# Sharing three of the first eight down-projection weight splits between ScalarE and VectorE at the end of the FFN up phase

A Trainium2 kernel in raw Bass, reviewed for correctness before it was run.

## The reference

~~~python
import math
import jax, jax.numpy as jnp
from jax import lax
import numpy as np
D_MODEL = 1024
BATCH = 1
SEQ = 1024
DEPTH = 1
DEC_BATCH = 1
DEC_SEQ = 32
PAST_LEN = 128
CHUNK = 64
Q_BLOCK = 128
RET_HEADS = 4
RET_DK = 128
RET_DV = 256
DA_HEADS = 4
DA_DK = 128
DA_DV = 256
D_FF = 2816
CONV_W = 3
PLE_DIM = 256
ROPE_THETA = 10000.0
EPS = 1e-6
RET_QK = RET_HEADS * RET_DK
RET_V = RET_HEADS * RET_DV
DA_QK = DA_HEADS * 2 * DA_DK
DA_V = DA_HEADS * DA_DV
IN_WIDTHS = (RET_QK, RET_QK, RET_V, RET_V, DA_QK, DA_QK, DA_V, D_MODEL, D_MODEL)
D_IN = sum(IN_WIDTHS)
SPLIT_IDX = [int(v) for v in np.cumsum(IN_WIDTHS)[:-1]]
kernel_name = 'hybrid_retention_diffattn_stream_step'
def rms_norm(x, g=None):
    xf = x.astype(jnp.float32)
    y = xf * lax.rsqrt(jnp.mean(xf * xf, axis=-1, keepdims=True) + EPS)
    if g is not None:
        y = y * g.astype(jnp.float32)
    return y.astype(x.dtype)
def rope(x, pos):
    d = x.shape[-1]
    inv = ROPE_THETA ** (-jnp.arange(0, d, 2, dtype=jnp.float32) / d)
    ang = pos.astype(jnp.float32)[:, None] * inv[None, :]
    ang = jnp.concatenate([ang, ang], axis=-1)
    shape = (1, pos.shape[0]) + (1,) * (x.ndim - 3) + (d,)
    cos = jnp.cos(ang).reshape(shape)
    sin = jnp.sin(ang).reshape(shape)
    xf = x.astype(jnp.float32)
    rot = jnp.concatenate([-xf[..., d // 2:], xf[..., :d // 2]], axis=-1)
    return (xf * cos + rot * sin).astype(x.dtype)
def ret_log_gamma():
    return jnp.log(1.0 - jnp.exp2(-5.0 - jnp.arange(RET_HEADS, dtype=jnp.float32)))
def retention_chunk(q, k, v, S, log_g):
    C = q.shape[1]
    idx = jnp.arange(C, dtype=jnp.float32)
    diff = idx[:, None] - idx[None, :]
    decay = jnp.where(diff >= 0, jnp.exp(log_g[:, None, None] * jnp.maximum(diff, 0.0)), 0.0)
    scores = jnp.einsum('bihd,bjhd->bhij', q, k) * decay[None]
    intra = jnp.einsum('bhij,bjhe->bihe', scores, v)
    q_decay = jnp.exp((idx + 1.0)[:, None] * log_g[None, :])
    inter = jnp.einsum('bihd,bhde->bihe', q, S) * q_decay[None, :, :, None]
    k_decay = jnp.exp((C - 1.0 - idx)[:, None] * log_g[None, :])
    S_new = jnp.exp(C * log_g)[None, :, None, None] * S + jnp.einsum('bjhd,bjhe->bhde', k * k_decay[None, :, :, None], v)
    return intra + inter, S_new
def retention_prompt(q, k, v, log_g):
    B, S = q.shape[:2]
    n = S // CHUNK
    def to_chunks(t):
        return t.reshape((B, n, CHUNK) + t.shape[2:]).transpose(1, 0, 2, 3, 4)
    def step(state, xs):
        qc, kc, vc = xs
        o, state = retention_chunk(qc, kc, vc, state, log_g)
        return state, o
    S0 = jnp.zeros((B, RET_HEADS, RET_DK, RET_DV), jnp.float32)
    S_fin, o = lax.scan(step, S0, (to_chunks(q), to_chunks(k), to_chunks(v)))
    o = o.transpose(1, 0, 2, 3, 4).reshape(B, S, RET_HEADS, RET_DV)
    return o, S_fin
def diff_core(q, k, v, mask, lam):
    s = jnp.einsum('bqhmd,bkhmd->bhmqk', q, k, preferred_element_type=jnp.float32) * (DA_DK ** -0.5)
    if mask is not None:
        s = jnp.where(mask, s, jnp.finfo(jnp.float32).min)
    p = jax.nn.softmax(s, axis=-1)
    a = p[:, :, 0] - lam * p[:, :, 1]
    return jnp.einsum('bhqk,bkhe->bqhe', a.astype(v.dtype), v)
def diff_attn_prompt(q, k, v, lam):
    B, S = q.shape[:2]
    nb = S // Q_BLOCK
    qb = q.reshape(B, nb, Q_BLOCK, DA_HEADS, 2, DA_DK).transpose(1, 0, 2, 3, 4, 5)
    k_chunk = jnp.arange(S) // CHUNK
    def one_block(args):
        qi, bi = args
        q_chunk = (bi * Q_BLOCK + jnp.arange(Q_BLOCK)) // CHUNK
        mask = k_chunk[None, :] <= q_chunk[:, None]
        return diff_core(qi, k, v, mask, lam)
    o = lax.map(one_block, (qb, jnp.arange(nb)))
    return o.transpose(1, 0, 2, 3, 4).reshape(B, S, DA_HEADS, DA_DV)
def layer(x, ple, pos, past, lp, layer_idx):
    B, T, _ = x.shape
    h = rms_norm(x, lp['g_mix'])
    z = h @ lp['w_in']
    rq, rk, rv, rg, dq, dk, dv, ga, gb = jnp.split(z, SPLIT_IDX, axis=-1)
    log_g = ret_log_gamma()
    rq = rope(rq.reshape(B, T, RET_HEADS, RET_DK), pos).astype(jnp.float32)
    rk = (rope(rk.reshape(B, T, RET_HEADS, RET_DK), pos) * (RET_DK ** -0.5)).astype(jnp.float32)
    rv = rv.reshape(B, T, RET_HEADS, RET_DV).astype(jnp.float32)
    if past is None:
        o_r, S_new = retention_prompt(rq, rk, rv, log_g)
    else:
        o_r, S_new = retention_chunk(rq, rk, rv, past[2].astype(jnp.float32), log_g)
    o_r = rms_norm(o_r).astype(x.dtype).reshape(B, T, RET_V) * jax.nn.silu(rg)
    branch_a = o_r @ lp['w_ret_br']
    lam_init = 0.8 - 0.6 * math.exp(-0.3 * layer_idx)
    lam = (jnp.exp(jnp.sum(lp['lam_q1'].astype(jnp.float32) * lp['lam_k1'].astype(jnp.float32)))
           - jnp.exp(jnp.sum(lp['lam_q2'].astype(jnp.float32) * lp['lam_k2'].astype(jnp.float32))) + lam_init)
    dq = rope(rms_norm(dq.reshape(B, T, DA_HEADS, 2, DA_DK), lp['g_qn']), pos)
    dk = rope(rms_norm(dk.reshape(B, T, DA_HEADS, 2, DA_DK), lp['g_kn']), pos)
    dv = dv.reshape(B, T, DA_HEADS, DA_DV)
    if past is None:
        o_d = diff_attn_prompt(dq, dk, dv, lam)
    else:
        k_all = jnp.concatenate([past[0].astype(dk.dtype), dk], axis=1)
        v_all = jnp.concatenate([past[1].astype(dv.dtype), dv], axis=1)
        o_d = diff_core(dq, k_all, v_all, None, lam)
    o_d = (rms_norm(o_d, lp['g_dnorm']) * (1.0 - lam_init)).reshape(B, T, DA_V)
    branch_b = o_d @ lp['w_da_br']
    m = jax.nn.sigmoid(ga) * branch_a + jax.nn.sigmoid(gb) * branch_b
    x = x + m @ lp['w_out']
    u = rms_norm(x, lp['g_ffn']) @ lp['w_up']
    buf = jnp.zeros((B, CONV_W - 1, 2 * D_FF), u.dtype) if past is None else past[3].astype(u.dtype)
    u_full = jnp.concatenate([buf, u], axis=1)
    cw = lp['conv_w']
    c = sum(cw[j] * u_full[:, j:j + T] for j in range(CONV_W)) + lp['conv_b']
    cg, cv = jnp.split(c, 2, axis=-1)
    x = x + (jax.nn.silu(cg) * cv) @ lp['w_down']
    conv_new = u_full[:, -(CONV_W - 1):]
    x = x + jax.nn.sigmoid(rms_norm(x, lp['g_ple']) @ lp['w_ple_gate']) * (ple @ lp['w_ple'])
    return x, (dk, dv, S_new, conv_new)
def setup_inputs(seed: int = 0) -> dict:
    key = jax.random.key(seed)
    ks = iter(jax.random.split(key, 32))
    def nrm(shape, scale):
        return jax.random.normal(next(ks), shape, jnp.float32) * scale
    def gain(shape):
        return 1.0 + nrm(shape, 0.02)
    return {
        'x_prompt': nrm((BATCH, SEQ, D_MODEL), 1.0),
        'x_sample': nrm((DEC_BATCH, DEC_SEQ, D_MODEL), 1.0),
        'cache_k': nrm((DEPTH, DEC_BATCH, PAST_LEN, DA_HEADS, 2, DA_DK), 1.0),
        'cache_v': nrm((DEPTH, DEC_BATCH, PAST_LEN, DA_HEADS, DA_DV), 1.0),
        'state_ret': nrm((DEPTH, DEC_BATCH, RET_HEADS, RET_DK, RET_DV), 0.3),
        'state_conv': nrm((DEPTH, DEC_BATCH, CONV_W - 1, 2 * D_FF), 1.0),
        'p_prompt': nrm((DEPTH, BATCH, SEQ, PLE_DIM), 1.0),
        'p_sample': nrm((DEPTH, DEC_BATCH, DEC_SEQ, PLE_DIM), 1.0),
        'g_mix': gain((DEPTH, D_MODEL)),
        'w_in': nrm((DEPTH, D_MODEL, D_IN), D_MODEL ** -0.5),
        'g_qn': gain((DEPTH, DA_DK)),
        'g_kn': gain((DEPTH, DA_DK)),
        'lam_q1': nrm((DEPTH, DA_DK), 0.1),
        'lam_k1': nrm((DEPTH, DA_DK), 0.1),
        'lam_q2': nrm((DEPTH, DA_DK), 0.1),
        'lam_k2': nrm((DEPTH, DA_DK), 0.1),
        'g_dnorm': gain((DEPTH, DA_DV)),
        'w_ret_br': nrm((DEPTH, RET_V, D_MODEL), RET_V ** -0.5),
        'w_da_br': nrm((DEPTH, DA_V, D_MODEL), DA_V ** -0.5),
        'w_out': nrm((DEPTH, D_MODEL, D_MODEL), D_MODEL ** -0.5),
        'g_ffn': gain((DEPTH, D_MODEL)),
        'w_up': nrm((DEPTH, D_MODEL, 2 * D_FF), D_MODEL ** -0.5),
        'conv_w': nrm((DEPTH, CONV_W, 2 * D_FF), CONV_W ** -0.5),
        'conv_b': nrm((DEPTH, 2 * D_FF), 0.02),
        'w_down': nrm((DEPTH, D_FF, D_MODEL), D_FF ** -0.5),
        'g_ple': gain((DEPTH, D_MODEL)),
        'w_ple_gate': nrm((DEPTH, D_MODEL, D_MODEL), D_MODEL ** -0.5),
        'w_ple': nrm((DEPTH, PLE_DIM, D_MODEL), PLE_DIM ** -0.5),
    }
def reference(x_prompt, x_sample, cache_k, cache_v, state_ret, state_conv, p_prompt, p_sample,
              g_mix, w_in, g_qn, g_kn, lam_q1, lam_k1, lam_q2, lam_k2, g_dnorm, w_ret_br, w_da_br,
              w_out, g_ffn, w_up, conv_w, conv_b, w_down, g_ple, w_ple_gate, w_ple):
    pos_p = jnp.arange(x_prompt.shape[1])
    pos_s = PAST_LEN + jnp.arange(x_sample.shape[1])
    yp, ys = x_prompt, x_sample
    kp, ks_, vp, vs, rp, rs, cp, cs = [], [], [], [], [], [], [], []
    for i in range(DEPTH):
        lp = dict(g_mix=g_mix[i], w_in=w_in[i], g_qn=g_qn[i], g_kn=g_kn[i], lam_q1=lam_q1[i],
                  lam_k1=lam_k1[i], lam_q2=lam_q2[i], lam_k2=lam_k2[i], g_dnorm=g_dnorm[i],
                  w_ret_br=w_ret_br[i], w_da_br=w_da_br[i], w_out=w_out[i], g_ffn=g_ffn[i],
                  w_up=w_up[i], conv_w=conv_w[i], conv_b=conv_b[i], w_down=w_down[i],
                  g_ple=g_ple[i], w_ple_gate=w_ple_gate[i], w_ple=w_ple[i])
        yp, (k1, v1, s1, c1) = layer(yp, p_prompt[i], pos_p, None, lp, i)
        ys, (k2, v2, s2, c2) = layer(ys, p_sample[i], pos_s,
                                     (cache_k[i], cache_v[i], state_ret[i], state_conv[i]), lp, i)
        kp.append(k1); ks_.append(k2); vp.append(v1); vs.append(v2)
        rp.append(s1); rs.append(s2); cp.append(c1); cs.append(c2)
    return (yp, ys, jnp.stack(kp), jnp.stack(ks_), jnp.stack(vp), jnp.stack(vs),
            jnp.stack(rp), jnp.stack(rs), jnp.stack(cp), jnp.stack(cs))
_drawn_inputs = setup_inputs
def setup_inputs(seed=0):
    import zlib
    import numpy as np
    out = dict(_drawn_inputs(seed))
    spreads = {}
    factors = {'g_qn': 6.474, 'g_dnorm': 6.877, 'g_ffn': 2.92, 'conv_b': 4.584, 'g_ple': 8.0}
    for name, (base, spread) in spreads.items():
        noise = np.random.default_rng([zlib.crc32(name.encode()), seed]).standard_normal(out[name].shape)
        drawn = base * np.exp(spread * noise) if base else spread * noise
        out[name] = __import__('jax').numpy.asarray(drawn.astype(out[name].dtype))
    for name, factor in factors.items():
        out[name] = (out[name] * factor).astype(out[name].dtype)
    return out
~~~

## The kernel before

This version passed the check below.

Parts that the change does not touch are left out, as marked.

~~~python
import math
from contextlib import ExitStack
import concourse.bass as bass
from concourse import mybir
F32 = mybir.dt.float32
F32R = mybir.dt.float32r
ALU = mybir.AluOpType
ACT = mybir.ActivationFunctionType
AX_X = mybir.AxisListType.X
P = 128
D = 1024
KT = D // P
NP = 1024
NS = 32
NT = NP + NS
PAST = 128
TILES = NP // P + 1
LAST = TILES - 1
THIRD = NT // 3
HEADS = 4
DK, DV = 128, 256
FF = 2816
FT = FF // P
GAP = 2
UW = NT + 2 * GAP
CW = UW - GAP
EPS = 1e-6
LAM_INIT = 0.8 - 0.6 * math.exp(-0.3 * 0)
MASKED = -1e30
SLOTS = 8
RAW = 4
C_RQ, C_RK, C_RV, C_RG, C_DQ, C_DK, C_DV, C_GA = 0, 512, 1024, 2048, 3072, 4096, 5120, 6144
GATES = 24
FIRST = 15
U_RET = FIRST
U_DIFF = U_RET + 4 * HEADS
U_BRIDGE = U_DIFF + 3
U_B = U_DIFF + 1 + 8 * HEADS
U_UP = U_B + 24
PLAIN = 2
BILINEAR = FT - PLAIN
U_DOWN = U_UP + 2 * PLAIN
U_PLE = U_DOWN + 3 * 24
A_DIFF = FIRST + 1
A_UP = A_DIFF
A_PLE = A_UP + 2 * PLAIN
RET_TILES = HEADS * TILES
PERIOD = TILES + 3
DIFF_STEPS = (HEADS - 1) * PERIOD + TILES + 5
EARLY = 3
PA_SLOT, PB_SLOT = 0, 4
BRIDGE_SLOT = 3
DIFF_GATE_SLOTS = (3, 7)
GATE_BANKS = (3, 2, 0, 1, 3, 2)
L_B1 = TILES
L_B2 = L_B1
L_FFN = L_B2 + 48
H_DOWN = L_FFN + 24
H_PLE = H_DOWN + 3 * FT
# ... lines 60 to 62 left out
def fill_at(step, lag):
    h, k = divmod(step - lag - TILES, PERIOD)
    return (h, k) if 0 <= h < HEADS and k < 3 else None
def freed(i, n):
    return n if i == 0 else n - 1
L_DOWN = L_FFN + 24
L_PLE = L_DOWN + 3 * FT
PG_SLOTS = (4, 5, 2)
PLE_SLOTS = (3, 8)
DOWN_SLOTS = (4, 5, 6, 0, 7, 1, 2, 3)
HALF = NT // 2
QUARTER = HALF // 2
KH = KT // 2
RAW_HALVES = 6
NEEDS = {"P1": ("V1", "Y11"), "P2": ("V2", "Y21"), "P3": ("S4", "Y22"), "P4": ("G2", "T4"),
         "P5": ("S1", "T1"), "P6": ("S2", "T2"), "P7": ("S3", "T3")}
ORDER = ("P1", "P6", "P7", "P4", "P5", "P2", "P3")
SUMS = ("U1", "U2", "G first", "V kept", "G second", "V first", "V second")
RAW_ORDER = ("V1", "G1", "G2", "V2")
ROUNDED = ("V1", "G2", "V2", "S2", "S3", "S1", "S4")
PREPARED = ("-V1", "S1", "S2", "S3", "S4", "-S2", "-S3", "-G2", "-S1", "-V2", "-S4")
HID_GROUPS = (0, 3, 7, 11, 16, FT - 1, FT)
CHUNKS, RING = 36, 6
GATE_PIECES = 4
SQ_DOWN, SSQ_DOWN = 24, 21
HC = 2 * P + 4
def rows(i):
    return P if i < LAST else NS
def products_done(p, name):
    return 7 * p + ORDER.index(name) + 1
def added(p, name):
    return 7 * p + SUMS.index(name) + 1
def prepared(p, name):
    return 11 * p + PREPARED.index(name) + 1
def rounded(p, name):
    return 7 * p + ROUNDED.index(name) + 1
def kernel_program(nc, t):
    with ExitStack() as ctx:
        def sb(name, shape, dt=F32):
            return ctx.enter_context(nc.sbuf_tensor(name, shape, dt))
        def sem(name):
            return ctx.enter_context(nc.semaphore(name))
        def dram(name, shape):
            return nc.dram_tensor(name, shape, F32, kind="Internal").ap()
        w_raw_at = -(-nc.sbuf_base // 32) * 32
        w_raw = sb("w_raw", [P, RAW, 8 * P])
        w_hi = sb("w_hi", [P, SLOTS, 8 * P], F32R)
        w_lo_at = -(-nc.sbuf_base // 32) * 32
        w_lo = sb("w_lo", [P, SLOTS, 8 * P], F32R)
        w_hi_at = w_raw_at + 4 * RAW * 8 * P
        w_all = nc.alloc_sbuf_tensor_at("w_all", [P, 2 * SLOTS * 8 * P], F32R, offset=w_hi_at)
        w_sum = nc.alloc_sbuf_tensor_at("w_sum", [P, 2 * SLOTS * 8 * P], F32, offset=w_hi_at)
        raw_half = nc.alloc_sbuf_tensor_at("raw_half", [P, RAW_HALVES, KH * P], F32, offset=w_raw_at)
        t_left = nc.alloc_sbuf_tensor_at("t_left", [P, 8 * P + 2 * 8 * P], F32R, offset=w_raw_at + 4 * 3 * 8 * P)
        x_late = nc.alloc_sbuf_tensor_at("x_late", [P, 4, D], F32, offset=w_lo_at + 4 * 4 * 8 * P)
        a_hi = sb("a_hi", [P, KT * NT], F32R)
# ... lines 119 to 139 left out
        ps = ctx.enter_context(nc.psum_tensor("ps", [P, 8, 512], F32))
# ... lines 141 to 159 left out
        def gate_done(m):
            return A_PLE + (m + 1 if m < 2 else 4 * m - 1)
        def gate_unit(m):
            return m if m < 2 else m + 2
        def ple_done(m):
# ... lines 165 to 167 left out
        def acc(n):
            b = 3 * (n % 2)
            return ps[:, b:b + 3, 0:THIRD]
        def wk(w, slot, k):
            return w[:, slot, k * P:(k + 1) * P]
        xin = scr[:, 0:5 * D].rearrange("p (b n) -> p b n", b=5)
# ... lines 174 to 190 left out
        class Carve:
            def __init__(self, tensor, words):
                self.tensor, self.words, self.at = tensor, words, 0
            def take(self, n):
# ... lines 195 to 265 left out
        S = {n: sem(n) for n in names.split()}
# ... lines 267 to 292 left out
        def done(eng, name, n):
            sem_name, base = later[name]
            eng.wait_ge(S[sem_name], base + n)
        def signal(instruction, name, n=1):
            instruction.then_inc(S[later[name][0]], n)
        def half_landed(eng, q):
# ... lines 299 to 305 left out
        def lo_half(p, product, tensor=None):
            at = 9 * 8 * P + (7 * (1 - p % 2) + ORDER.index(product)) * KH * P
            return (w_all if tensor is None else tensor)[:, at:at + KH * P]
        def hi_at(s):
            return 0 if s == 7 else 3 * 8 * P if s == 8 else (2 + s) * 8 * P
        def lo_at(s):
            return 8 * P if s == 7 else 15 * 8 * P if s == 8 else (9 + s) * 8 * P
        def down_slot(j):
            return DOWN_SLOTS[j % SLOTS]
        def t1_hi(kk, c):
# ... lines 316 to 372 left out
        def product(m):
            return spare(m % 2)
        def down_words(j):
            return 8 * P if j % 3 < 2 else (FT - 16) * P
        def third_of(v, c):
# ... lines 378 to 408 left out
        def _(sp):
# ... lines 410 to 412 left out
            def weights(before, j, src, wait=True):
                if wait:
                    sp.wait_ge(S["w_split"], before + (j - 3))
                dst = w_raw[:, j % RAW, 0:src.shape[1] * src.shape[2]]
                sp.dma_start(dst.rearrange("p (k c) -> p k c", k=src.shape[1]), src).then_inc(w_landed[j % RAW], 16)
            def first_weights(j):
                weights(0, j, w_in[:, :, C_RG + j * P:C_RG + (j + 1) * P], wait=False)
# ... lines 420 to 464 left out
            def load_half(p, name):
                n = RAW_ORDER.index(name)
                q, c, k0 = 4 * p + n, (0 if name[0] == "G" else FF) + (PLAIN + p) * P, KH * (name[1] == "2")
                if q < RAW_HALVES:
                    sp.wait_ge(S["w_split"], U_UP + q // 2 + 1)
                    sp.wait_ge(S["piece_free"], 2 * (CHUNKS - RING + q + 1))
                elif n < 2:
# ... lines 472 to 519 left out
        def _(pool):
            def split(before, j, slot, words=8 * P, others=0):
                landed = (before + (j - j % RAW)) * 4 + 16
                pool.wait_ge(w_landed[j % RAW], landed)
                pool.sem_inc(S["w_begun"], 1)
                raw = w_raw[:, j % RAW, 0:words]
# ... lines 526 to 529 left out
                pool.tensor_scalar(hi, raw, 1.0, 0.0, ALU.mult, ALU.add).then_inc(S["w_hi_done"], 1)
                pool.wait_ge(S["w_hi_done"], before + (j + 1 - others))
                pool.tensor_tensor(lo, raw, hi.bitcast(F32), ALU.subtract).then_inc(S["w_split"], 1)
            for j in range(8):
                if j:
# ... lines 535 to 569 left out
                    else:
                        pool.wait_ge(S["acc_done"], A_DIFF)
                    split(0, unit + 6 + j, DIFF_GATE_SLOTS[j])
            for j in range(8):
                if j == 0:
                    pool.wait_ge(S["pa_done"], HEADS * TILES)
                    pool.wait_ge(S["a_done"], HEADS * TILES - 1)
                if j in DIFF_GATE_SLOTS:
                    wait_piece(pool, HEADS - 1, 4 + (j == DIFF_GATE_SLOTS[1]), S["gate_part"])
                if j == PB_SLOT:
                    pool.wait_ge(S["pb_done"], HEADS * TILES)
                split(U_B, j, j)
            for b in range(1, 3):
                for j in range(8):
                    pool.wait_ge(S["piece_done"], 24 * b - 8 + j + 1)
                    split(0, U_B + 8 * b + j, j)
            for j in range(4):
                pool.wait_ge(S["piece_done"], 64 + j + 1)
                split(U_UP, j, j)
            final = BILINEAR - 1
            for j in range(8):
                name = {3: "P6", 4: "P5", 5: "P5", 6: "P2", 7: "P3"}.get(j)
                done(pool, "product_done", products_done(final, name) if name else products_done(final - 1, "P3"))
                if j == 6:
                    pool.wait_ge(S["lo_done"], L_DOWN + FT - 1)
                split(U_DOWN, j, down_slot(j), words=down_words(j))
            def down_lo(before, j):
                slot, words = down_slot(j), down_words(j)
                pool.wait_ge(S["down_hi"], before + (j - 7))
                pool.tensor_tensor(w_all[:, lo_at(slot):lo_at(slot) + words], w_raw[:, j % RAW, 0:words],
                                   w_all[:, hi_at(slot):hi_at(slot) + words].bitcast(F32),
                                   ALU.subtract).then_inc(S["w_split"], 1)
            for j in range(8, 24):
                down_lo(0, j)
            with pool.Fori(1, 3) as third:
                for j in range(24):
                    down_lo(third * 24, j)
            for m in range(2):
                pool.wait_ge(S["down_done"], 22 + m)
                split(U_PLE, m, PG_SLOTS[m], others=64)
            pool.wait_ge(S["lo_done"], L_PLE + 3 * KT)
            pool.wait_ge(S["down_done"], 24)
            for j in range(2):
                split(U_PLE, 2 + j, PLE_SLOTS[j], others=64)
            for m in range(2, 8):
                if m > 2:
                    pool.wait_ge(S["acc_done"], gate_done(m - 3))
                split(U_PLE, gate_unit(m), PG_SLOTS[m % 3], others=64)
        @block.tensor
        def _(pe):
            def three(out, lhs, rhs, start, stop):
                pe.matmul(out, lhs[0], rhs[0], start=start, stop=False)
                pe.matmul(out, lhs[0], rhs[1], start=False, stop=False)
                return pe.matmul(out, lhs[1], rhs[0], start=False, stop=stop)
            def bank_piece(n, slot, k, c):
                at = slice(k * NT + c * THIRD, k * NT + (c + 1) * THIRD)
                return three(acc(n)[:, c, :], (wk(w_hi, slot, k), wk(w_lo, slot, k)),
                             (a_hi[:, at], a_lo[:, at]), k == 0, k == KT - 1)
            def feature_tile(n, slot, release=False):
                for k in range(KT):
                    for c in range(3):
                        last = bank_piece(n, slot, k, c)
                    if release and k < KT - 1:
                        last.then_inc(S["a_used"], 1)
                return last
            def up_pair(sums):
                for c in range(3):
                    for m in range(2):
                        if c == 0:
                            pe.wait_ge(S["w_split"], U_UP + m + 1)
                        pe.wait_ge(S["piece_free"], 67 + c + 3 * m)
                        for k in range(KT):
# ... lines 642 to 666 left out
            def first_gate(n, c, k0=0, k1=KT):
                if c == 0 and k0 == 0:
                    pe.wait_ge(S["w_split"], n + 1)
                pe.wait_ge(S["lo_done"], 3 * (c + 1))
                if n == 1 and c:
# ... lines 672 to 689 left out
            half = KT // 2
            pe.wait_ge(S["w_split"], 1)
            pe.wait_ge(S["hi_done"], 3)
            first_passes(0, ((w_hi, a_hi), (w_lo, a_hi)), k1=half)
# ... lines 694 to 706 left out
            def gate_tile(j):
                pe.wait_ge(S["w_split"], j + 1)
                pe.wait_ge(S["acc_free"], j - 1)
                feature_tile(j, j % SLOTS).then_inc(S["acc_done"], 1)
# ... lines 711 to 726 left out
            for j in range(5, FIRST - 1):
                gate_tile(j)
            def gate_third(bank, slot, c, k0=0, k1=KT):
                for k in range(k0, k1):
                    at = slice(k * NT + c * THIRD, k * NT + (c + 1) * THIRD)
# ... lines 732 to 749 left out
            j = FIRST - 1
            pe.wait_ge(S["w_split"], j + 1)
            pe.wait_ge(S["acc_free"], j - 1)
            for c in range(3):
                gate_third(c, j % SLOTS, c).then_inc(S["acc_done" if c == 2 else "gate_part"], 1)
            for s in range(RET_TILES + 4):
                n = s
                if n < RET_TILES:
                    h, i = divmod(n, TILES)
                    if i == 0:
                        pe.wait_ge(S["w_split"], U_RET + 4 * h + 4)
                    if n >= 3:
                        pe.wait_ge(S["rope_done"], 2 * (n - 2))
# ... lines 763 to 766 left out
                    if n == LAST:
                        pe.wait_ge(S["x_ev"], TILES + len(pairs) * 2)
                    project(n % 3, i, 4 * (h % 2), 4 * (h % 2) + 4).then_inc(S["ret_proj"], 1)
                c = s - RET_TILES
                if 0 <= c < 3:
                    if c == 0:
                        pe.wait_ge(S["w_split"], U_BRIDGE + 1)
                    pe.wait_ge(S["v_done"], RET_TILES - 2 + c)
                    pe.wait_ge(S["rope_done"], 2 * (RET_TILES - 2 + c))
# ... lines 776 to 816 left out
                if n == RET_TILES - 1:
                    pe.wait_ge(S["w_split"], U_DIFF + 3)
                    pe.wait_ge(S["gate_ev"], GATE_PIECES - 1)
                    project(0, 0, PA_SLOT, PA_SLOT + 3, k1=EARLY)
# ... lines 821 to 829 left out
            def gate_half(h, k0):
                if k0 == 0:
                    pe.wait_ge(S["w_split"], 8 * h + (U_DIFF + 8))
                    pe.wait_ge(S["d_rope"], 2 * (h * TILES + TILES - 1))
                    pe.wait_ge(S["d_v"], h * TILES + TILES - 1)
                return gate_third(GATE_BANKS[0], DIFF_GATE_SLOTS[0], 0, k0, k0 + KT // 2)
            def gate_fill(h, n):
                if n < 2:
                    pe.wait_ge(S["w_split"], 8 * h + (U_DIFF + 8 + n))
                if n < 2:
                    pe.wait_ge(S["d_rope"], 2 * (h * TILES + TILES - 1))
# ... lines 841 to 891 left out
            def branch_piece(p):
                b, c, m = p // 24, p // 8 % 3, p % 8
                if c == 0:
                    pe.wait_ge(S["w_split"], U_B + 8 * b + m + 1)
                bank_clear(p)
                if m == 0 and b == 0:
# ... lines 898 to 909 left out
            for s in range(DIFF_STEPS):
                now, turned, scored, weighed, normed = (tile_at(s, lag) for lag in range(5))
                fill = fill_at(s, 0)
                if now and now[2]:
                    h, i, n = now
                    if i == 0:
                        pe.wait_ge(S["w_split"], 8 * h + (U_DIFF + 4))
                        wait_piece(pe, h - 1, 2, S["gate_ev"])
                    if i == 1:
# ... lines 919 to 980 left out
                if now:
                    h, i, n = now
                    if i == 0:
                        pe.wait_ge(S["w_split"], 8 * h + (U_DIFF + 7))
                        if h:
                            wait_piece(pe, h - 1, 3, S["gate_ev"])
# ... lines 987 to 1023 left out
            for half in range(2):
                pe.wait_ge(S["w_split"], U_UP + 2 + half + 1)
                pe.wait_ge(S["acc_free"], A_UP + half + 1)
                feature_tile(half, 2 + half).then_inc(S["acc_done"], 1)
# ... lines 1028 to 1072 left out
            with pe.Fori(0, 3) as third:
                pe.wait_ge(S["down_free"], third * 8 + 2)
                for k in range(FT):
                    if k % 8 == 0:
                        pe.wait_ge(S["w_split"], third * 24 + (U_DOWN + 3 + k // 8 + 1))
                    pe.wait_ge(S["lo_done"], third * FT + (L_DOWN + k + 1))
                    for m in range(2):
# ... lines 1080 to 1083 left out
                for m in range(2, 8):
                    pe.wait_ge(S["down_free"], third * 8 + (m + 1))
                    for k in range(FT):
                        if k % 8 == 0:
                            pe.wait_ge(S["w_split"], third * 24 + (U_DOWN + 3 * m + k // 8 + 1))
                        last = down_piece(m, k)
                        if m == 7 and k < FT - 1:
                            last.then_inc(S["hid_used"], 1)
                    last.then_inc(S["down_done"], 1)
            def out_rows(m):
                for part, (i0, i1) in enumerate(((0, 4), (4, 8), (8, 9))):
                    if part < 2 and m:
                        pe.wait_ge(S["y_ev"], 3 * m - 2 + part)
                    for i in range(i0, i1):
# ... lines 1098 to 1101 left out
                        elif i in (0, 2, 5):
                            pe.wait_ge(S["y_done"], m + 1 + (0, 2, 5).index(i))
                        last = pe.transpose(ps[0:r, row_bank(m, part), (i % 4) * P:(i % 4 + 1) * P],
                                            x(m)[:, i * P:i * P + r], ident[:, :])
# ... lines 1106 to 1176 left out
            gate_piece3(1, 2, k0=4).then_inc(S["acc_done"], 1)
            pe.wait_ge(S["w_split"], U_PLE + 4)
            pe.wait_ge(S["ple_lo"], 5)
            ple_product(0)
# ... lines 1181 to 1194 left out
        def _(act):
# ... lines 1196 to 1199 left out
            def x_hi(i):
                at = slice(i * P, i * P + rows(i))
                act.wait_ge(S["pre_done"], i + 1)
                act.activation(a_hi_k[:, :, at], a_pre_k[:, :, at], ACT.Copy).then_inc(S["hi_done"], 1)
            def x_copy(i):
                act.copy(full_k[:, :, i * P:i * P + rows(i)], x_block(i)).then_inc(S["x_ev"], 1)
# ... lines 1206 to 1244 left out
            for j, k0 in enumerate(pair_k0):
                n = pair_at[j][1]
                for m, part in enumerate((a_hi_k, a_lo_k)):
                    act.activation(pairs[j][:, :, m, :], part[:, k0:k0 + n, NP:NT].bitcast(F32), ACT.Copy).then_inc(S["x_ev"], 1)
            def head_loads(h):
                b = h % 2
# ... lines 1251 to 1261 left out
            for s in range(RET_TILES + 6):
# ... lines 1263 to 1321 left out
                if 0 <= n < RET_TILES:
# ... lines 1323 to 1325 left out
                    if n >= 1:
                        act.wait_ge(S["ot_lo"], n)
                        act.wait_ge(S["ot_hst"], 16 * n)
                    act.activation(o_hi[:, :, 0:r], o_t[:, b, :, 0:r], ACT.Copy).then_inc(S["ot_hi"], 1)
                    act.wait_ge(S["ot_hi"], n + 1)
                    act.dma_start(oa_d[0, 2 * h:2 * h + 2, :, i * P:i * P + r].rearrange("m p n -> p m n"),
# ... lines 1332 to 1347 left out
            def operand_hi(c):
                act.wait_ge(op_in[c], 48)
                for k in range(KT):
                    act.activation(third_of(ahi(k), c), third_of(apre(k), c), ACT.Copy).then_inc(S["hi_done"], 1)
            def chunk_load(q):
                b, c, m = q // 12, q // 4 % 3, 2 * (q % 4)
# ... lines 1354 to 1516 left out
            def normed_hi(c, k):
                done(act, "y_norm", KT * c + k + 1)
                act.activation(third_of(ahi(k), c), third_of(x(k), c), ACT.Copy).then_inc(S["hi_done"], 1)
            def x_store(c, m):
                act.dma_start(x2_d[m][:, c * THIRD:(c + 1) * THIRD], third_of(x(m), c)).then_inc(x_out[c], 16)
            for third9 in range(9):
# ... lines 1523 to 1536 left out
                if 4 <= third9 <= 6:
                    for k in range(KT):
                        act.wait_ge(S["x_add"], 8 * (third9 - 4) + k + 1)
                        act.activation(third_of(ahi(k), third9 - 4), third_of(x(k), third9 - 4), ACT.Copy).then_inc(S["hi_done"], 1)
                if b < 2:
                    act.wait_ge(S["piece_free"], 8 * third9 + 4)
# ... lines 1543 to 1624 left out
            def t_rounded(name):
                done(act, "t_sum", 3 if name == "T2" else 1 if name == "T1" else 2 if name == "T3" else 4)
                if name == "T2":
                    act.wait_ge(S["w_split"], U_UP + 4)
                    act.wait_ge(S["acc_done"], A_UP + 2)
                    out = t_left[:, 0:KH * HALF].rearrange("p (k n) -> p k n", k=KH)
                    last = act.activation(out, block_of(full, KH, 1), ACT.Copy)
                elif name == "T1":
                    act.wait_ge(S["acc_done"], A_UP + 2)
                    src = block_of(full, 0, 0)
                    act.activation(t_left[:, KH * HALF:5 * HALF], src[:, 0, :], ACT.Copy)
                    act.activation(t1_hi(1, 0), src[:, 1, 0:QUARTER], ACT.Copy)
                    act.activation(t1_hi(1, 1), src[:, 1, QUARTER:HALF], ACT.Copy)
                    last = act.activation(t_row[:, 0:2 * HALF].rearrange("p (k n) -> p k n", k=2), src[:, 2:4, :], ACT.Copy)
                elif name == "T3":
                    act.wait_ge(S["acc_done"], A_UP + 4)
                    last = act.activation(block_of(a_hi, 0, 1), block_of(full, 0, 1), ACT.Copy)
                else:
                    act.wait_ge(S["acc_done"], A_UP + 4)
                    last = act.activation(block_of(a_lo, 0, 1), block_of(full, KH, 0), ACT.Copy)
                signal(last, "t_hi")
            def hi_of_hidden(g, third):
                act.wait_ge(hid_in[g], third * 16 + (32 if g == 0 else 16))
                for k in range(*hid_group(g)):
                    cut = slice(k * THIRD, (k + 1) * THIRD)
                    act.activation(a_hi[:, cut], a_pre[:, cut], ACT.Copy).then_inc(S["hi_done"], 1)
            evict_plain(0, 0)
            first_tap(0, 0)
            evict_plain(0, 1)
            t_rounded("T2")
            t_rounded("T1")
            for name in ROUNDED[:3]:
                round_weights(0, name)
            silu_of(0)
            first_tap(0, 1)
            for name in ROUNDED[3:]:
                round_weights(0, name)
            store_hidden(0)
            evict_plain(1, 0)
            first_tap(1, 0)
            evict_plain(1, 1)
            t_rounded("T3")
            t_rounded("T4")
            for p in range(BILINEAR):
                g = PLAIN + p
                first_tap(g - 1, 1)
                silu_of(g - 1)
                kept_product(p)
                if p < BILINEAR - 1:
                    for name in ROUNDED[:3]:
                        round_weights(p + 1, name)
                store_hidden(g - 1)
                if p < BILINEAR - 1:
                    for name in ROUNDED[3:]:
                        round_weights(p + 1, name)
                else:
                    done(act, "product_done", products_done(p, "P4"))
                    for group in range(3):
                        act.wait_ge(S["hid_st"], 32 * hid_group(group)[1])
                        load_hidden(act, group, 0)
                    for group in range(2):
                        hi_of_hidden(group, 0)
                first_tap(g, 0)
            hi_of_hidden(2, 0)
            silu_of(FT - 1)
            hi_of_hidden(3, 0)
            first_tap(FT - 1, 1)
            hi_of_hidden(4, 0)
            store_hidden(FT - 1)
            act.wait_ge(S["hid_st"], 32 * FT)
            load_hidden(act, 5, 0)
            hi_of_hidden(5, 0)
            act.dma_start(ple_in[:, 0:LAST, :], t["p_prompt"][0, 0].rearrange("(i p) c -> p i c", p=P)).then_inc(S["ple_in"], 16)
            act.dma_start(ple_in[0:NS, LAST, :], t["p_sample"][0, 0]).then_inc(S["ple_in"], 16)
            def square_of_third(third, m):
                act.wait_ge(S["down_free"], third * 8 + (9 + m))
                cut = bass.ds(third * THIRD, THIRD)
                if m >= 2:
                    act.wait_ge(S["ssq_done"], third * 7 + (SSQ_DOWN + m - 1))
                act.activation(row(1, THIRD) if m else row(0)[:, cut], x(m)[:, cut],
                               ACT.Square).then_inc(S["sq_done"], 1)
            def weights_hi(third, m, following):
                for j in range(3 * m + 8, 3 * m + 11):
                    if j < 24 or following:
                        slot, words = down_slot(j), down_words(j)
                        act.wait_ge(S["down_done"], third * 8 + (m + 1))
                        act.wait_ge(w_landed[j % RAW], (third * 24 + (U_DOWN + j - j % RAW)) * 4 + 16)
                        act.activation(w_all[:, hi_at(slot):hi_at(slot) + words], w_raw[:, j % RAW, 0:words],
                                       ACT.Copy).then_inc(S["down_hi"], 1)
            def down_third(third, following):
                for m in range(7):
# ... lines 1716 to 1740 left out
            def ple_hi_part(b):
                act.wait_ge(S["down_done"], 24)
                act.wait_ge(S["ple_tr"], b + 1)
                act.activation(ple_part(ple_hi, b), ple_block(b), ACT.Copy).then_inc(S["ple_hi"], 1)
            act.wait_ge(S["down_done"], 24)
            act.wait_ge(S["down_free"], 8 * 4)
# ... lines 1747 to 1791 left out
        def _(dve):
# ... lines 1793 to 1805 left out
            def x_lo_part(i):
                at = slice(i * P, i * P + rows(i))
                dve.wait_ge(S["hi_done"], i + 1)
                dve.tensor_tensor(a_lo_k[:, :, at], a_pre_k[:, :, at], a_hi_k[:, :, at].bitcast(F32),
                                  ALU.subtract).then_inc(S["lo_done"], 1)
            for i in range(3):
                pre(i)
# ... lines 1813 to 1857 left out
            dve.wait_ge(S["lam_e"], 1)
            dve.scalar_tensor_tensor(neg_lam, lamt[:, 7:8], LAM_INIT, lamt[:, 6:7], ALU.subtract, ALU.subtract).then_inc(S["g_scaled"], 1)
            dve.wait_ge(S["head_const"], 4 * 16)
            dve.tensor_scalar(gqk[:, 0, :], gqk[:, 0, :], DK ** -0.5, None, ALU.mult).then_inc(S["g_scaled"], 1)
# ... lines 1862 to 1875 left out
            def operand_lo(t):
                for k in range(KT):
                    dve.wait_ge(S["hi_done"], L_B2 + 8 * t + k + 1)
                    dve.tensor_tensor(third_of(alo(k), t % 3), third_of(apre(k), t % 3),
                                      third_of(ahi(k), t % 3).bitcast(F32), ALU.subtract).then_inc(S["lo_done"], 1)
            def rotate(src, i, b, groups, prods, before_p, done):
                r, ti = rows(i), i if i < LAST else PAST // P
# ... lines 1883 to 1891 left out
                out = qk[0:r, b, 0:groups * P].rearrange("p (g s c) -> p g s c", g=groups, s=2)
                dve.tensor_tensor(out[:, :, 0, :], x4[:, :, 0, :], bb[:, :, 0, :], ALU.subtract).then_inc(done, 1)
                dve.tensor_tensor(out[:, :, 1, :], x4[:, :, 1, :], bb[:, :, 1, :], ALU.add).then_inc(done, 1)
            for s in range(RET_TILES + 5):
                n = s - 5
                if 0 <= n < RET_TILES:
                    r, b = rows(n % TILES), n % 2
                    dve.wait_ge(S["ot_hi"], n + 1)
                    dve.tensor_tensor(o_t[:, b, :, 0:r].bitcast(F32R), o_t[:, b, :, 0:r], o_hi[:, :, 0:r].bitcast(F32),
                                      ALU.subtract).then_inc(S["ot_lo"], 1)
                c = s - RET_TILES - 1
                if 0 <= c < 3:
# ... lines 1904 to 2132 left out
            def normed_lo(c, k):
                dve.wait_ge(S["hi_done"], L_FFN + c * KT + k + 1)
                dve.tensor_tensor(third_of(alo(k), c), third_of(x(k), c),
                                  third_of(ahi(k), c).bitcast(F32), ALU.subtract).then_inc(S["lo_done"], 1)
            def x_lo(t, k):
                dve.wait_ge(S["hi_done"], L_B2 + 8 * t + k + 1)
                dve.tensor_tensor(third_of(alo(k), t % 3), third_of(x(k), t % 3), third_of(ahi(k), t % 3).bitcast(F32),
                                  ALU.subtract).then_inc(S["lo_done"], 1)
            def chunk_scaled(q):
                if q < 24 and is_scaled(q):
# ... lines 2143 to 2261 left out
                    "G first": (first_half(u_g), shifted(u_g), "P4", "U2"),
                    "V kept": (shifted(u_v), shifted(u_v), "P5", "U2"),
                    "V first": (first_half(u_v), v_of(p), "P2", None)}[name]
                if name == "U1":
                    done(dve, "sums_copied", p + 1)
                    done(dve, "tap_done", 2 * g)
                    dve.wait_ge(S["conv_t"], 4 * g)
                if after:
                    done(dve, "sums_added", added(p, after))
                done(dve, "product_done", products_done(p, other))
                signal(dve.tensor_tensor(out, one, sums_of(p, other), ALU.add), "sums_added")
            def add_last(p, name):
                u, other, after = (u_g, "P5", "V kept") if name == "G second" else (u_v, "P3", "V first")
                done(dve, "sums_added", added(p, after))
                done(dve, "product_done", products_done(p, other))
                b, at, n = sums_of(p, other), 2 * GAP + HALF, QUARTER - NS
                dve.tensor_tensor(u[:, at - GAP:at - GAP + QUARTER], u[:, at:at + QUARTER], b[:, 0, :], ALU.add).then_inc(S["q_moved"], 1)
                dve.tensor_tensor(u[:, UW - NS:UW], u[:, UW - NS:UW], b[:, 1, n:QUARTER], ALU.add)
                dve.wait_ge(S["q_moved"], 2 * p + (1 if name == "G second" else 2))
                signal(dve.tensor_tensor(u[:, at - GAP + QUARTER:at - GAP + QUARTER + n],
                                         u[:, at + QUARTER:at + QUARTER + n], b[:, 1, 0:n], ALU.add), "sums_added")
            def lo_of_hidden(g, third):
                for k in range(*hid_group(g)):
                    cut = slice(k * THIRD, (k + 1) * THIRD)
                    dve.wait_ge(S["hi_done"], third * FT + (H_DOWN + k + 1))
                    dve.tensor_tensor(a_lo[:, cut], a_pre[:, cut], a_hi[:, cut].bitcast(F32),
                                      ALU.subtract).then_inc(S["lo_done"], 1)
            t_sums()
            conv(0, 0)
            t_low("T2")
            t_low("T1")
            prepare(0, PREPARED[:5])
            conv(0, 1)
            hidden(0)
            prepare(0, PREPARED[5:10])
            conv(1, 0)
            t_low("T3")
            t_low("T4")
            for p in range(BILINEAR):
                g = PLAIN + p
                more = p < BILINEAR - 1
                if p:
                    add_last(p - 1, "V second")
                prepare(p, PREPARED[10:])
                conv(g - 1, 1)
                hidden(g - 1)
                add_sum(p, "U1")
                if more:
                    prepare(p + 1, PREPARED[:2])
                add_sum(p, "U2")
                if more:
                    prepare(p + 1, PREPARED[2:5])
                add_sum(p, "G first")
                if more:
                    prepare(p + 1, PREPARED[5:8])
                add_sum(p, "V kept")
                add_last(p, "G second")
                if more:
                    prepare(p + 1, PREPARED[8:10])
                else:
                    for group in range(2):
                        lo_of_hidden(group, 0)
                conv(g, 0)
                add_sum(p, "V first")
            lo_of_hidden(2, 0)
            add_last(BILINEAR - 1, "V second")
            lo_of_hidden(3, 0)
            conv(FT - 1, 1)
            hidden(FT - 1)
            for group in range(4, 6):
                lo_of_hidden(group, 0)
            def down_sum(third, m):
                cut = bass.ds(third * THIRD, THIRD)
                if m == 0 and third == 0:
                    done(dve, "x_first_back", 16)
                if m == 0 and third == 1:
                    done(dve, "x_back", 32)
                dve.wait_ge(S["down_done"], third * 8 + (m + 1))
                dve.tensor_tensor(x(m)[:, cut], x(m)[:, cut], ps[:, (m + 6) % 8, 0:THIRD], ALU.add).then_inc(S["down_free"], 1)
            def down_squares(third, m):
                add_squares(row(0)[:, bass.ds(third * THIRD, THIRD)], row(1, THIRD),
                            third * 8 + (SQ_DOWN + m + 1), third * 7 + (SSQ_DOWN + m - 1))
            def down_third(third, following):
# ... lines 2345 to 2360 left out
            def gated_lo(c, k):
                dve.wait_ge(S["hi_done"], H_PLE + c * KT + k + 1)
                dve.scalar_tensor_tensor(part3(a_lo, c, k), third_of(x(k), c), cols[:, 16 + k:17 + k],
                                         part3(a_hi, c, k).bitcast(F32), ALU.mult, ALU.subtract).then_inc(S["lo_done"], 1)
            def ple_lo_part(b):
                dve.wait_ge(S["ple_hi"], b + 1)
                dve.tensor_tensor(ple_part(ple_lo, b), ple_block(b), ple_part(ple_hi, b).bitcast(F32),
                                  ALU.subtract).then_inc(S["ple_lo"], 1)
            for third in range(2):
                down_third(third, True)
# ... lines 2371 to 2415 left out
INPUTS = ["x_prompt", "x_sample", "cache_k", "cache_v", "state_ret", "state_conv", "p_prompt", "p_sample",
          "g_mix", "w_in", "g_qn", "g_kn", "lam_q1", "lam_k1", "lam_q2", "lam_k2", "g_dnorm", "w_ret_br",
          "w_da_br", "w_out", "g_ffn", "w_up", "conv_w", "conv_b", "w_down", "g_ple", "w_ple_gate", "w_ple"]
OUTPUTS = [("y_prompt", (1, NP, D)), ("y_sample", (1, NS, D)),
# ... lines 2420 to 2444 left out
def kernel(**inputs):
# ... lines 2446 to 2451 left out
    t = {n: nc.dram_tensor(n, a.shape, F32, kind="ExternalInput").ap() for n, a in arrays.items()}
    for n, shape in OUTPUTS:
        t[n] = nc.dram_tensor(n, shape, F32, kind="ExternalOutput").ap()
# ... lines 2455 to 2458 left out
~~~

## The change

The first eight weight units of the down projection were all split into rounded high and residual low parts by GpSimd. Units 3, 4 and 5 now get their high part from a ScalarE copy (`shared_hi`) and their low part from a VectorE subtract (`shared_lo`). Both are placed in or right after the last bilinear trip, where those engines have room. GpSimd only forwards completion into `w_split`, so every existing consumer of that count stays as it was. The aim is to have the second output tile's weights ready sooner when the down projection starts.

~~~diff
--- before.py
+++ after.py
@@ -80,8 +80,9 @@
 SUMS = ("U1", "U2", "G first", "V kept", "G second", "V first", "V second")
 RAW_ORDER = ("V1", "G1", "G2", "V2")
 ROUNDED = ("V1", "G2", "V2", "S2", "S3", "S1", "S4")
 PREPARED = ("-V1", "S1", "S2", "S3", "S4", "-S2", "-S3", "-G2", "-S1", "-V2", "-S4")
+DOWN_SHARED = (3, 4, 5)
 HID_GROUPS = (0, 3, 7, 11, 16, FT - 1, FT)
 CHUNKS, RING = 36, 6
 GATE_PIECES = 4
 SQ_DOWN, SSQ_DOWN = 24, 21
@@ -93,8 +94,10 @@
 def added(p, name):
     return 7 * p + SUMS.index(name) + 1
 def prepared(p, name):
     return 11 * p + PREPARED.index(name) + 1
+def shared_done(j, each):
+    return each * BILINEAR + DOWN_SHARED.index(j) + 1
 def rounded(p, name):
     return 7 * p + ROUNDED.index(name) + 1
 def kernel_program(nc, t):
     with ExitStack() as ctx:
@@ -587,13 +590,18 @@
                 pool.wait_ge(S["piece_done"], 64 + j + 1)
                 split(U_UP, j, j)
             final = BILINEAR - 1
             for j in range(8):
-                name = {3: "P6", 4: "P5", 5: "P5", 6: "P2", 7: "P3"}.get(j)
+                if j in DOWN_SHARED:
+                    done(pool, "w_prepared", shared_done(j, 11))
+                    pool.wait_ge(S["w_split"], U_DOWN + j)
+                    pool.sem_inc(S["w_split"], 1)
+                    continue
+                name = {6: "P2", 7: "P3"}.get(j)
                 done(pool, "product_done", products_done(final, name) if name else products_done(final - 1, "P3"))
                 if j == 6:
                     pool.wait_ge(S["lo_done"], L_DOWN + FT - 1)
-                split(U_DOWN, j, down_slot(j), words=down_words(j))
+                split(U_DOWN, j, down_slot(j), words=down_words(j), others=len(DOWN_SHARED) if j > 5 else 0)
             def down_lo(before, j):
                 slot, words = down_slot(j), down_words(j)
                 pool.wait_ge(S["down_hi"], before + (j - 7))
                 pool.tensor_tensor(w_all[:, lo_at(slot):lo_at(slot) + words], w_raw[:, j % RAW, 0:words],
@@ -605,17 +613,17 @@
                 for j in range(24):
                     down_lo(third * 24, j)
             for m in range(2):
                 pool.wait_ge(S["down_done"], 22 + m)
-                split(U_PLE, m, PG_SLOTS[m], others=64)
+                split(U_PLE, m, PG_SLOTS[m], others=64 + len(DOWN_SHARED))
             pool.wait_ge(S["lo_done"], L_PLE + 3 * KT)
             pool.wait_ge(S["down_done"], 24)
             for j in range(2):
-                split(U_PLE, 2 + j, PLE_SLOTS[j], others=64)
+                split(U_PLE, 2 + j, PLE_SLOTS[j], others=64 + len(DOWN_SHARED))
             for m in range(2, 8):
                 if m > 2:
                     pool.wait_ge(S["acc_done"], gate_done(m - 3))
-                split(U_PLE, gate_unit(m), PG_SLOTS[m % 3], others=64)
+                split(U_PLE, gate_unit(m), PG_SLOTS[m % 3], others=64 + len(DOWN_SHARED))
         @block.tensor
         def _(pe):
             def three(out, lhs, rhs, start, stop):
                 pe.matmul(out, lhs[0], rhs[0], start=start, stop=False)
@@ -1642,8 +1650,13 @@
                 else:
                     act.wait_ge(S["acc_done"], A_UP + 4)
                     last = act.activation(block_of(a_lo, 0, 1), block_of(full, KH, 0), ACT.Copy)
                 signal(last, "t_hi")
+            def shared_hi(j):
+                done(act, "product_done", products_done(BILINEAR - 1, {3: "P6", 4: "P5", 5: "P4"}[j]))
+                act.wait_ge(w_landed[j % RAW], (U_DOWN + j - j % RAW) * 4 + 16)
+                at, words = hi_at(down_slot(j)), down_words(j)
+                signal(act.activation(w_all[:, at:at + words], w_raw[:, j % RAW, 0:words], ACT.Copy), "w_rounded")
             def hi_of_hidden(g, third):
                 act.wait_ge(hid_in[g], third * 16 + (32 if g == 0 else 16))
                 for k in range(*hid_group(g)):
                     cut = slice(k * THIRD, (k + 1) * THIRD)
@@ -1677,15 +1690,18 @@
                 if p < BILINEAR - 1:
                     for name in ROUNDED[3:]:
                         round_weights(p + 1, name)
                 else:
+                    shared_hi(3)
                     done(act, "product_done", products_done(p, "P4"))
                     for group in range(3):
                         act.wait_ge(S["hid_st"], 32 * hid_group(group)[1])
                         load_hidden(act, group, 0)
-                    for group in range(2):
-                        hi_of_hidden(group, 0)
+                    shared_hi(4)
+                    hi_of_hidden(0, 0)
                 first_tap(g, 0)
+            hi_of_hidden(1, 0)
+            shared_hi(5)
             hi_of_hidden(2, 0)
             silu_of(FT - 1)
             hi_of_hidden(3, 0)
             first_tap(FT - 1, 1)
@@ -2279,8 +2295,14 @@
                 dve.tensor_tensor(u[:, UW - NS:UW], u[:, UW - NS:UW], b[:, 1, n:QUARTER], ALU.add)
                 dve.wait_ge(S["q_moved"], 2 * p + (1 if name == "G second" else 2))
                 signal(dve.tensor_tensor(u[:, at - GAP + QUARTER:at - GAP + QUARTER + n],
                                          u[:, at + QUARTER:at + QUARTER + n], b[:, 1, 0:n], ALU.add), "sums_added")
+            def shared_lo(j):
+                slot, words = down_slot(j), down_words(j)
+                done(dve, "w_rounded", shared_done(j, 7))
+                signal(dve.tensor_tensor(w_all[:, lo_at(slot):lo_at(slot) + words], w_raw[:, j % RAW, 0:words],
+                                         w_all[:, hi_at(slot):hi_at(slot) + words].bitcast(F32), ALU.subtract),
+                       "w_prepared")
             def lo_of_hidden(g, third):
                 for k in range(*hid_group(g)):
                     cut = slice(k * THIRD, (k + 1) * THIRD)
                     dve.wait_ge(S["hi_done"], third * FT + (H_DOWN + k + 1))
@@ -2310,18 +2332,22 @@
                     prepare(p + 1, PREPARED[:2])
                 add_sum(p, "U2")
                 if more:
                     prepare(p + 1, PREPARED[2:5])
+                else:
+                    shared_lo(3)
                 add_sum(p, "G first")
                 if more:
                     prepare(p + 1, PREPARED[5:8])
                 add_sum(p, "V kept")
                 add_last(p, "G second")
                 if more:
                     prepare(p + 1, PREPARED[8:10])
                 else:
-                    for group in range(2):
-                        lo_of_hidden(group, 0)
+                    shared_lo(4)
+                    lo_of_hidden(0, 0)
+                    lo_of_hidden(1, 0)
+                    shared_lo(5)
                 conv(g, 0)
                 add_sum(p, "V first")
             lo_of_hidden(2, 0)
             add_last(BILINEAR - 1, "V second")
~~~

## The check

The check is the build for the chip, then a run in the instruction-level simulator with its race detector on. The run must end, and the outputs must be finite and agree with the reference within bounds. The ways it can end:

A. it passes
B. a data race: two accesses to the same memory (SBUF, PSUM or DRAM) that nothing orders, a PSUM bank conflict among them
C. a semaphore race: a wait that different increments can meet, or an increment or clear that is not ordered with a wait and can change what the wait sees
D. deadlock or hang: instructions wait on each other for ever, whether the build finds the cycle, the simulator stops, or the run times out
E. NaN or inf turns up in an output or on the way
F. wrong values: finite, but they differ from the reference by more than the check allows
G. a read of memory that was never written or still holds another tile's data, or an access out of bounds
H. the build refuses the kernel: no space, an operand or instruction that the hardware rules do not allow, or a check of the builder such as low-precision accumulation
I. the chip stops the program with an error

## The review, before the run

**`w_split` totals and order.** Constants give U_UP = 88, U_DOWN = 92, U_PLE = 164, BILINEAR = 20 and final trip 19. For j = 3, 4, 5 GpSimd waits `w_prepared`, then `pool.wait_ge(S["w_split"], U_DOWN + j)`, then adds one by `sem_inc`. The wait at j = 3 needs 95, so the asynchronous increments of splits 0 to 2 have landed before the sequencer's increment. The count still advances once per unit in order. The tensor engine's waits up to `U_DOWN + 6` for tiles 0 and 1 keep their meaning.

**`w_hi_done`.** Units 3 to 5 no longer increment it. At j = 6 the wait is 92 + 7 − 3 = 96, and the increments are 92 + 3 + 1 = 96. For PLE unit 0 the wait is 164 + 1 − 67 = 98, and the increments are 92 + 5 + 1 = 98. The two PLE loops and the pair between them were all updated.

**`w_rounded` and `w_prepared`.** Seven and eleven signals for each of 20 trips give 140 and 220. `shared_done` then asks for 141 to 143 and 221 to 223. The last regular prepare is `PREPARED[10:]` at the top of trip 19, ahead of `shared_lo(3)`, so no regular signal can stand in for a shared one.

**Raw slots.** Units 3, 4, 5 sit in raw slots 3, 0, 1. 92 is a multiple of 4, and the `w_landed` thresholds in `shared_hi` equal those of `split`. Overwriting loads 7, 8, 9 wait for `w_split` of 96, 97, 98. Each follows the matching `sem_inc`, hence the VectorE read, hence the ScalarE read and its landing wait. This also orders the next DMA increment of each `w_landed` semaphore after the wait.

**Destination regions, in 1024-word blocks of `w_all`.**
- Unit 3 (slot 0) writes blocks 2 and 9. For odd trip 19, block 9 holds the low halves of P1 and P6, and the wait is P6.
- Unit 4 (slot 7) writes blocks 0 and 1, under `t_left` with T2 and T1. P5 follows P6 in `ORDER`, so waiting for P5 covers both.
- Unit 5 (slot 1) writes blocks 3 and 10. Block 10 is P7 and P4, so the weaker P4 wait is enough. ScalarE has also already waited for P5 at unit 4.
- The high halves appear to mirror this layout, although their helper is not shown. Units 3 and 4 keep their old thresholds.

**Later reuse.** `weights_hi` rewrites slots 0, 7, 1 for units 11 to 13 after `down_done` reaches 2, the end of the tile that reads units 3 to 5. `down_lo` follows through `down_hi`.

**Deadlock.** `shared_lo(3)` needs `shared_hi(3)`, which needs load 3 and P6 of trip 19. ScalarE's earlier work needs `hidden(g - 1)`, P1 of trip 19, its own earlier hidden stores and older VectorE results. P5 can need at most kept P1 or U1, both ahead of the new VectorE wait. `first_tap(g, 0)` needs sums that precede `shared_lo(4)`. `lo_of_hidden(1, 0)` waits for work after that tap, with nothing flowing back. Behind load 3 and its waits, loads 4 and 5 need only splits 0 and 1.

**Moved hidden rounding.** `hi_of_hidden(1, 0)` now follows the tap, but `hi_done` still counts groups 0, 1, 2 in order. The P4 wait still precedes every write to `a_hi`.

**Numerics and operands.** The copy to F32R and the subtract match `weights_hi` and `down_lo`. Unit 5 uses 768 words on both sides. Both VectorE inputs start at partition 0. No PSUM operand is added.

**Least trusted place.** The skipped splits also skip `pool.sem_inc(S["w_begun"], 1)`, and no reader of `w_begun` is visible. The `later` table is hidden too; a semaphore reused after `w_rounded` or `w_prepared` with a fixed base would now be three too high. The earlier PLE code already lived with 64 uncounted units on `w_begun`, which suggests that any readers are early ones. The sync queue's exact waits before load 3 are also hidden, but raw slot 3 holds T2, so P6 is the natural one.

A 81%, B 5%, C 4%, D 6%, E 0.5%, F 2%, G 0.5%, H 0.5%, I 0.5%.

Forecast: A.

## The result

The version passed the check. It also gave the right result on a Trainium2 chip.

## An earlier try

An earlier version of this change failed with a semaphore race:

~~~text
SemaphoreRace: SP (I-520) waits for semaphore $138 w_split >= 95, which can be met by Pool (I-1255) (incremented it to 95) and also by Pool (I-1257) (incremented it to 96): on hardware the wait may pass after either.
~~~

From that version to this one:

~~~diff
--- before.py
+++ after.py
@@ -587,18 +587,19 @@
                     pool.wait_ge(S["piece_done"], 24 * b - 8 + j + 1)
                     split(0, U_B + 8 * b + j, j)
             for j in range(4):
                 pool.wait_ge(S["piece_done"], 64 + j + 1)
                 split(U_UP, j, j)
             final = BILINEAR - 1
             for j in range(8):
                 if j in DOWN_SHARED:
                     done(pool, "w_prepared", shared_done(j, 11))
+                    pool.wait_ge(S["w_split"], U_DOWN + j)
                     pool.sem_inc(S["w_split"], 1)
                     continue
                 name = {6: "P2", 7: "P3"}.get(j)
                 done(pool, "product_done", products_done(final, name) if name else products_done(final - 1, "P3"))
                 if j == 6:
                     pool.wait_ge(S["lo_done"], L_DOWN + FT - 1)
                 split(U_DOWN, j, down_slot(j), words=down_words(j), others=len(DOWN_SHARED) if j > 5 else 0)
             def down_lo(before, j):
                 slot, words = down_slot(j), down_words(j)
~~~

## Which parts matter

Each of these was run through the same check:

- the change without its part at lines 591 to 595 (from `name = {3: "P6", 4: "P5", 5: "P5", 6: "P2", 7: "P3"}.get(j)`) of the kernel before: failed with a data race ("RaceCondition: Single-core race (core 0) / WRITE(w_all_49) without proper synchronization with prior op READ(w_all_49) which is DVE instruction #2150, but this WRITE is only synchronized with DVE instructions through #2144. / Prior Instruction I-24188 : DVE TensorTensor wait:S[qk_ev]>=177 out=[dt.float32r@w_all_49_set+9216:[[16384, 128], [1, 1024]]] in=[dt.float32@w_raw_set+3072:[[4096, 128], [1, 1024]], dt.float32@w_all_49_set+2048:[[16384, 128], [1, 1024]]] op=AluOpType.subtract  update:S[sc_done]++1")

## Why

The change holds because the `w_split` count still names finished units in order, and each buffer it takes over has a wait behind it.

**The forwarded count decided the earlier try.** U_DOWN is 92, so splits 0 to 2 bring `w_split` to 93, 94 and 95, each by a `then_inc` on a Pool subtract that fires on completion. Units 3 to 5 instead use `pool.sem_inc(S["w_split"], 1)`, which the Pool sequencer performs.

The Trainium skill, "PSUM — Partial Sum Buffer", says a sequencer instruction waits only for earlier ones to be dispatched, not finished. Without the extra wait, unit 3's increment could therefore overtake unit 2's. The tool said so: the SP wait for `w_split >= 95` "can be met by Pool (I-1255)" and "also by Pool (I-1257)".

By `before + (j - 3)`, 95 is the wait of load 6, which overwrites raw slot 2, the slot unit 2's subtract reads. `pool.wait_ge(S["w_split"], U_DOWN + j)` asks for 95 before unit 3's increment, so only unit 2 can raise the count to 95. Adding that line is the only difference from the failed try.

**One splitter per unit.** The run that kept the old Pool loop left GpSimd splitting units 3 to 5 as well, and ended in a data race on `w_all`. The printed prior read writes at 9216 (block 9) and reads `w_raw` at 3072 (slot 3) and `w_all` at 2048 (block 2), which is `shared_lo(3)`. The later write is not named; GpSimd's own high part of unit 3 would fit. The `continue` removes that second writer.

**Completion before forwarding.** `done(pool, "w_prepared", shared_done(j, 11))` asks for 221 to 223 above the base that `done` adds, after 220 ordinary signals. The VectorE read of the raw slot and its write of the low part come before the count, so loads 7 to 9 (waits 96 to 98) cannot overwrite raw words in use. Dropping this wait would free slots and release consumers early (not run).

In the printed race, `qk_ev` is waited to 177. That fits 141, from `shared_done(3, 7)`, plus a base of 36, which equals `RET_TILES`; the table that sets the base is left out, so this agrees with the seven-per-trip count without proving it.

**`w_hi_done`.** Three units no longer raise it. At j = 6 the wait is 92 + 7 − 3 = 96, which is exactly reached; without `others` it would be 99 and GpSimd would stop. The first PLE unit waits 164 + 1 − 67 = 98, and 92 + 5 + 1 reaches it; with 64 it would be 101. Both slips are not run.

**Destinations.** In trip 19, block 9 held low halves of P1 and P6, blocks 0 and 1 held parts of T2 and T1, and block 10 held P7 and P4. `shared_hi` waits for P6, P5 and P4. `ORDER` places P1 before P6, P6 before P5 and P7 before P4.

**Moved rounding.** VectorE runs `shared_lo(4)`, both `lo_of_hidden` calls and `shared_lo(5)` before `conv(g, 0)`. ScalarE runs `first_tap(g, 0)` before `hi_of_hidden(1, 0)` and `shared_hi(5)`. No cycle forms between these steps as long as the tap needs nothing after `add_last(p, "G second")`. The old order of `conv(g, 0)` ahead of `add_sum(p, "V first")` agrees with that, and the run ended.

**Not settled.** The helper that places the high halves (blocks 2 and 3) and the bodies of `first_tap` and `conv` are left out. The passing run is the evidence there. No timing is shown, so any gain in speed is open.

## On a chip

This version also gave the right result on a Trainium2 chip, so the basic question is answered by that stated result. One run does not show every timing between engines; for that the argument rests on the code's waits, in particular the added `w_split` wait before the sequencer's increment.

## The review in hindsight

The review was right, and its first step decided it: "The wait at j = 3 needs 95, so the asynchronous increments of splits 0 to 2 have landed before the sequencer's increment." The earlier try shows that this one line separates a pass from a semaphore race. The block map for unit 3 was confirmed by the offsets 9216, 2048 and 3072 in the left-out-part run.

There is one small gap. The review named the tensor engine's waits and loads 7 to 9 as users of the count, but not load 6, whose wait of 95 is the one the tool reported. `before + (j - 3)` with j = 6 would have shown it.

The place of least trust went to possible readers of `w_begun`, and to the table behind `done` and the waits before load 3, both left out of the listing. The runs put the fragile point at the `w_split` forwarding, which the review had already closed.

## What to carry to other kernels

When a unit of work moves to other engines and the old engine only forwards a count with a sequencer increment, first wait for the new engines' completion of that unit, and cover the count its own earlier instructions still owe with a wait or an explicit drain. Otherwise the forwarded increment can stand in for an unfinished one. Check every waiter on that count, including the loads that recycle input slots, and make sure the old engine no longer does the moved work as well.
